# A change to a kernel

A Trainium2 kernel in raw Bass. Each change is traced through the code before it is run; then its result is given, and at the end why.

## The inputs

From the reference program:

~~~python
D_MODEL = 1024
BATCH = 1
SEQ = 256
DEPTH = 2
GRID_W = 64
CTX_LEN = 256
N_MIXERS = 2
N_SUB = 3
D_FF = 2816
MACARON_W = 0.5
NORM_EPS = 1e-6
GDN_DK = 128
GDN_DV = 128
GDN_HEADS = D_MODEL // GDN_DV
GDN_CONV = 5
GDN_CHUNK = 64
GDN_IN = 4 * D_MODEL + 4 * GDN_HEADS
DIFF_HD = 64
DIFF_VD = 2 * DIFF_HD
DIFF_HEADS = D_MODEL // DIFF_VD
DIFF_IN = 3 * D_MODEL
Q_BLOCK = 128
ROPE_BASE = 10000.0
N_GDN = (DEPTH + 1) // 2
N_DIFF = DEPTH // 2
kernel_name = 'hybrid_gdn_diffattn_macaron_dit'
F32 = jnp.float32
_drawn_inputs = setup_inputs
def setup_inputs(seed: int = 0) -> dict:
    key = jax.random.key(seed)
    ks = jax.random.split(key, 24)
    nrm = jax.random.normal
    D = D_MODEL
    dt = jnp.exp(jax.random.uniform(ks[12], (N_GDN, 2, GDN_HEADS), F32, math.log(1e-3), math.log(1e-1)))
    return {
        'x': nrm(ks[0], (BATCH, SEQ, D), F32),
        'c': nrm(ks[1], (BATCH, D), F32),
        'ctx': nrm(ks[2], (BATCH, CTX_LEN, D), F32),
        'c_ctx': nrm(ks[3], (D,), F32),
        'w_mod': nrm(ks[4], (DEPTH, D, N_SUB * 3 * D), F32) * (0.5 * D ** -0.5),
        'b_mod': nrm(ks[5], (DEPTH, N_SUB * 3 * D), F32) * 0.02,
        'norm_pre': 1.0 + 0.02 * nrm(ks[6], (DEPTH, N_SUB, D), F32),
        'norm_post': 1.0 + 0.02 * nrm(ks[7], (DEPTH, N_SUB, D), F32),
        'ffn_w_in': nrm(ks[8], (DEPTH, 2, D, 2 * D_FF), F32) * D ** -0.5,
        'ffn_w_out': nrm(ks[9], (DEPTH, 2, D_FF, D), F32) * D_FF ** -0.5,
        'gdn_w_in': nrm(ks[10], (N_GDN, D, GDN_IN), F32) * D ** -0.5,
        'gdn_conv': nrm(ks[11], (N_GDN, GDN_CONV, 3 * D), F32) * GDN_CONV ** -0.5,
        'gdn_A_log': jnp.log(jax.random.uniform(ks[13], (N_GDN, 2, GDN_HEADS), F32, 1.0, 16.0)),
        'gdn_dt_bias': dt + jnp.log(-jnp.expm1(-dt)),
        'gdn_o_gain': 1.0 + 0.02 * nrm(ks[14], (N_GDN, GDN_DV), F32),
        'gdn_w_out': nrm(ks[15], (N_GDN, D, D), F32) * D ** -0.5,
        'diff_w_in': nrm(ks[16], (N_DIFF, D, DIFF_IN), F32) * D ** -0.5,
        'diff_lambda': nrm(ks[17], (N_DIFF, 4, DIFF_HD), F32) * 0.1,
        'diff_subln': 1.0 + 0.02 * nrm(ks[18], (N_DIFF, DIFF_VD), F32),
        'diff_w_out': nrm(ks[19], (N_DIFF, D, D), F32) * D ** -0.5,
    }
def setup_inputs(seed=0):
    import zlib
    import numpy as np
    out = dict(_drawn_inputs(seed))
    spreads = {}
    factors = {'norm_pre': 4.066,
     'norm_post': 5.508,
     'gdn_o_gain': 8.0,
     'diff_lambda': 5.719,
     'diff_subln': 8.0}
    for name, (base, spread) in spreads.items():
        noise = np.random.default_rng([zlib.crc32(name.encode()), seed]).standard_normal(out[name].shape)
        drawn = base * np.exp(spread * noise) if base else spread * noise
        out[name] = __import__('jax').numpy.asarray(drawn.astype(out[name].dtype))
    for name, factor in factors.items():
        out[name] = (out[name] * factor).astype(out[name].dtype)
    return out
~~~

## The kernel

This version passes the check below. Parts that the changes do not touch are left out, as marked.

~~~python
import math
from contextlib import ExitStack, contextmanager
import numpy as np
import concourse.bass as bass
from concourse import mybir
F32 = mybir.dt.float32
ALU = mybir.AluOpType
ACT = mybir.ActivationFunctionType
AX_X = mybir.AxisListType.X
ds = bass.ds
P = 128
D = 1024
KC = D // P
LAT = 256
CTX = 256
TOK = CTX + LAT
DFF = 2816
FC = DFF // P
# ... lines 19 to 52 left out
SIDES = 2 * KC // 2
PAIRS = 3 * KC // 2
IN_FAST = 2
# ... lines 56 to 59 left out
KEY_PAIRS, VALUE_PAIRS = 2, 2
# ... lines 61 to 105 left out
    at, places = 0, {}
# ... lines 107 to 153 left out
def hybrid_backbone(nc, x, c, ctx_in, c_ctx, w_mod, b_mod, norm_pre, norm_post, ffn_w_in, ffn_w_out,
# ... lines 155 to 165 left out
    with ExitStack() as ctx:
        def sb(name, shape):
            return ctx.enter_context(nc.sbuf_tensor(name, shape, F32))
        S = {name: ctx.enter_context(nc.semaphore(name)) for name in SEMAPHORES}
        w_landed = [ctx.enter_context(nc.semaphore(f"w_landed{i}")) for i in range(SLOTS)]
        m_landed = [ctx.enter_context(nc.semaphore(f"m_landed{i}")) for i in range(MSLOTS)]
        bank = ctx.enter_context(nc.psum_tensor("bank", [P, 8, 512], F32))
# ... lines 173 to 185 left out
        lamv = sb("lamv", [P, 8])
# ... lines 187 to 285 left out
        in_s1, in_s2, in_s3, in_s4 = [flat_big[:, (3 * KC + 2 * i) * TOK:(3 * KC + 2 * i + 2) * TOK].rearrange("p (a b) -> p a b", b=LAT)
# ... lines 287 to 312 left out
        attn_x = [room[:, 6 * TOK + 48 + i * TOK:6 * TOK + 48 + (i + 1) * TOK] for i in range(2)]
# ... lines 314 to 316 left out
        value_t = [mring[:, i, :] for i in range(4)] + [room[:, 4 * TOK:6 * TOK], room[:, spare_room:spare_room + 2 * TOK]]
        value_t = [a.rearrange("p (a b) -> p a b", b=LAT) for a in value_t]
# ... lines 319 to 322 left out
        def value_part(p, v, j):
            return v_rows[:, 2 * v:2 * v + 2, (2 * p + j) * LAT:(2 * p + j + 1) * LAT]
# ... lines 325 to 381 left out
        strassen0, sums0 = 3 * SIDES + PAIRS - IN_FAST, 3 * 8 + 4
# ... lines 383 to 405 left out
        def weights(u):
            gate, up = slot(u, KC, 256), slot(u + 1, KC, 256)
            return even(gate), odd(gate), even(up), odd(up)
# ... lines 409 to 554 left out
        def _(pe):
# ... lines 556 to 668 left out
            for n, (kind, l, j) in enumerate(SUBS):
                u0, g0 = unit0[n], group0[n]
# ... lines 671 to 701 left out
                if n in SPLIT:
# ... lines 703 to 722 left out
                    def ahead_p1(j, between=None):
# ... lines 724 to 726 left out
                        b11 = weights(u0 + j // 2 * 2)[0]
# ... lines 728 to 731 left out
                    def ahead_p2(j, between=None):
# ... lines 733 to 737 left out
                        b21 = weights(u0 + j // 2 * 2)[1]
                        last = product(j, b21, j % 2, a12, False, need=(lambda k: between() if k == 1 else None) if between else None)
                        last.then_inc(S["prod2_done"], 1)
                    def pair(j, c, short=False, sum_of=None, turn_of=None):
                        jj, x, z = c % 2, c % 2, 3
                        b11, b21, b12, b22 = weights(u0 + c // 2 * 2)
# ... lines 744 to 781 left out
                    def last_two(j, c, freed):
                        jj, x, z = c % 2, c % 2, 3
                        b22 = weights(u0 + c // 2 * 2)[3]
# ... lines 785 to 826 left out
                    def out_first(p):
                        at, done = p // (KC // 2), made_o + p
                        b11 = out_weights(uo, p)[0]
# ... lines 830 to 838 left out
                    def out_last_two(p):
                        at, done = p // (KC // 2), made_o + p
                        b22, t4 = out_weights(uo, p)[3], out_weights(uo, p)[1]
# ... lines 842 to 847 left out
                    def out_rest(p, between=None):
                        at, done = p // (KC // 2), made_o + p
                        t12, b21, t3, b22 = out_weights(uo, p)
                        a11, a12, s3_, a22 = out_inputs(at)
# ... lines 852 to 891 left out
                if kind == "gdn":
# ... lines 893 to 908 left out
                    a11, a12, a21, a22 = in_sides()
# ... lines 910 to 926 left out
                    def in_pair(c):
                        i, x = c - IN_FAST, c % 2
                        b11, b21, t3, b22 = in_weights(c)
# ... lines 930 to 1107 left out
                    def new_values(h, st):
                        for d in range(2):
# ... lines 1110 to 1112 left out
                            elif d == 0:
                                if h == 0:
                                    pe.wait_ge(S["acc_freed"], gz + KC - 1 + 5)
# ... lines 1116 to 1191 left out
                    pe.wait_ge(S["y11_added"], SIDES + PAIRS - IN_FAST)
                    early_gate(1)
                    pe.wait_ge(S["y21_added"], SIDES + PAIRS - IN_FAST)
# ... lines 1195 to 1201 left out
                    pe.wait_ge(S["acc_freed"], gz + 3 + 5)
                    rounds(delta_round)
                    pe.wait_ge(S["head_closed"], HEADS + 1)
                    def out_group(at, q, v, cols):
                        r = q // 2
                        unit_wait(uo + r, uo + r)
                        if at == 0 and q < len(EARLY_BANK):
                            pe.wait_ge(S["acc_freed"], go + q + 1)
# ... lines 1210 to 1219 left out
                if kind == "diff":
                    a11, a12, a21, a22 = in_sides()
                    def key_product(p, b, w, rhs, start, done, frees=False):
                        for k in range(KC // 2):
                            last = mm(bank[:, (g0 + b) % 4, 0:LAT], w[:, k, :], rhs[:, k, :], start=start and k == 0,
                                      stop=(k == KC // 2 - 1), skip_group_check=True)
                            if k == 0 and frees:
                                last.then_inc(S["unit_started"], 1)
                            if k == 1 and done == "out4_done":
                                last.then_inc(S["acc_done"], 2)
                        last.then_inc(S[done], 1)
                    def key_pair(p, unit):
                        b11, b21, t3, b22 = unit_quarters(unit)
                        t1, t2, t4 = key_t[3 * p:3 * p + 3]
                        pe.wait_ge(S["acc_freed"], g0 + 4 + p + 1)
                        key_product(p, p, b11, a11, True, "out1_done", frees=(p == 0))
                        if p:
                            key_last_two(p - 1, unit - 1)
                            pe.wait_ge(S["y11_added"], strassen0 + p)
                        else:
                            pe.wait_ge(S["acc_freed"], g0 + 4 + 2 + 1)
                        key_product(p, 2, b21, a12, True, "out2_done")
                        pe.wait_ge(S["o1_copied"], strassen0 + p + 1)
                        pe.wait_ge(S["o_weights_made"], 4 * strassen0 + 4 * p + 4)
                        pe.wait_ge(S["o_sums_made"], sums0 + 4)
                        key_product(p, p, t2, in_s2, False, "out6_done")
                        if p:
                            pe.wait_ge(S["y21_added"], strassen0 + p)
                        else:
                            pe.wait_ge(S["acc_freed"], g0 + 4 + 3 + 1)
                        key_product(p, 3, t3, in_s3, True, "out7_done")
                        pe.wait_ge(S["o2_copied"], strassen0 + p + 1)
                        key_product(p, p, t1, in_s1, False, "out5_done")
                    def key_last_two(p, unit):
                        pe.wait_ge(S["o4_copied"], strassen0 + p + 1)
                        key_product(p, p, unit_quarters(unit)[3], in_s4, False, "out3_done")
                        pe.wait_ge(S["y22_added"], strassen0 + p + 1)
                        key_product(p, 3, key_t[3 * p + 2], a22, False, "out4_done", frees=True)
                    for part in range(2):
                        for r in range(4):
                            if part == 0 and r < 2:
                                continue
                            ux = u0 + part * 4 + r
                            unit_wait(ux, ux)
                            if part == 0:
                                key_pair(r - 2, ux)
                                continue
                            if r == 0:
                                key_last_two(KEY_PAIRS - 1, ux - 1)
                            for jj in range(2):
                                g = g0 + part * 8 + 2 * r + jj
                                if r == 0 and jj == 0:
                                    pe.wait_ge(S["y12_copied"], strassen0 + KEY_PAIRS - 1)
                                if r == 0 and jj == 1:
                                    pe.wait_ge(S["y12_copied"], strassen0 + KEY_PAIRS)
                                if r == 1 and jj == 0:
                                    pe.wait_ge(S["y11_added"], strassen0 + KEY_PAIRS)
                                if r == 1 and jj == 1:
                                    pe.wait_ge(S["y21_added"], strassen0 + KEY_PAIRS)
                                group(g, g, slot(ux, KC, 256)[:, :, jj * P:(jj + 1) * P], lambda k: hs[:, k, CTX:TOK],
# ... lines 1280 to 1282 left out
                    def scores(n, ts):
                        for t in ts:
                            for m in range(2):
                                rows = slice(m * HALF, (m + 1) * HALF)
                                if n:
                                    of("probs_done", n - 1, 4, 2 * t + m + 1)
                                mm(bank[:, 4 + 2 * t + m, :], big[rows, n, t * P:(t + 1) * P], big[rows, n + KC, :],
                                   start=True, stop=True).then_inc(S["scores_done"], 1)
                    def value_product(p, b, x, w, start, done, frees=False):
                        for t in range(2):
                            for k in range(KC // 2):
                                last = mm(bank[:, (g0 + b) % 4, t * LAT:(t + 1) * LAT], x[:, k, t * P:(t + 1) * P], w[:, k, :],
                                          start=start and t == 0 and k == 0, stop=(k == KC // 2 - 1), skip_group_check=True)
                                if t == 0 and k == 0 and frees:
                                    last.then_inc(S["unit_started"], 1)
# ... lines 1298 to 1330 stand in the diff
                            if h:
                                of("a_copied", h - 1, 2, t + 1)
                            for kt in range(NC):
                                last = turn(bank[:, 2 + t, kt * P:(kt + 1) * P], amix[:, t, kt * P:(kt + 1) * P], ident)
                            last.then_inc(S["a_turned"], 1)
                    def attend(h):
                        of("a_copied", h, 2, 2)
# ... lines 1338 to 1346 left out
                    uo, go = u0 + 12, g0 + 32
                    def out_tile(q):
                        return slot(uo + q // 2, KC, 256)[:, :, (q % 2) * P:(q % 2 + 1) * P]
                    def out_early(q):
                        of("probs_done", HEADS - 1, 4, q + 1)
                        pe.wait_ge(S["head_closed"], HEADS + 2 + EARLY_HEADS)
                        unit_wait(uo + q // 2, uo + q // 2)
                        for k in range(EARLY_HEADS):
# ... lines 1355 to 1362 stand in the diff
                        if h:
# ... lines 1364 to 1369 stand in the diff
                        else:
                            out_early(1)
                        attend(h)
                    out_early(2)
                    square_sum(HEADS - 1)
                    out_early(3)
                    pe.wait_ge(S["head_closed"], 2 * HEADS + 2)
                    def out_group(at, q, v, cols):
                        r = q // 2
                        unit_wait(uo + r, uo + r)
                        if q < 4:
                            pe.wait_ge(S["acc_freed"], go + q + 1)
# ... lines 1382 to 1421 left out
                else:
# ... lines 1423 to 1428 left out
                    for q in range(KC):
# ... lines 1430 to 1433 left out
                        if q:
                            pe.wait_ge(S["acc_freed"], go + q + 4)
                            turn_row(hs, 5, q - 1)
                    post_sum(post_event(n, 0))
                    pe.wait_ge(S["acc_freed"], go + KC + 4)
# ... lines 1439 to 1441 left out
        def _(act):
            fn = nc.scalar.activation
            steps = Steps(act, S["act_steps"])
            def inv_root(dst, src, eps, scale):
                steps.link(fn(dst, src, ACT.Ln, bias=eps, scale=scale))
                return fn(dst, dst, ACT.Exp, scale=-0.5)
# ... lines 1448 to 1469 left out
            def affine(n, v, ks, after=0):
# ... lines 1471 to 1473 left out
                for k in ks:
                    act.wait_ge(S["h_scaled"], p * 4 + k // 2 + 1)
                    fn(hs[:, k, side[v]], hs[:, k, side[v]], ACT.Identity, bias=modv[:, m, v, k:k + 1],
                       scale=pre_scale[:, n, v, k:k + 1]).then_inc(S["h_ready"], 1 + (after if k == ks[-1] else 0))
            def copy_p1(n, j):
                act.wait_ge(S["prod1_done"], SPLIT.index(n) * FC + j + 1)
                width = split_of(n)[0]
                fn(p1c[j][:, 0:width], bank[:, (group0[n] + j) % 4, 0:width], ACT.Copy).then_inc(S["p1_copied"], 1)
# ... lines 1482 to 1497 left out
            for n, (kind, l, j) in enumerate(SUBS):
                g0 = group0[n]
                if n in SPLIT:
# ... lines 1501 to 1505 left out
                    def copy_u4(j, c):
                        act.wait_ge(S["prod5_done"], before + j + 1)
                        fn(u4c[c % 2][:, 0:width], x_bank(c), ACT.Copy).then_inc(S["u4_copied"], 1)
# ... lines 1509 to 1511 left out
                    def pair(j, c, short=False):
                        if not short or c:
                            copy_u4(j - 1, c + 3)
                        if not short:
                            act.wait_ge(S["prod1_done"], before + j + 1)
                            fn(p1c[c][:, 0:width], x_bank(c), ACT.Copy).then_inc(S["p1_copied"], 1)
# ... lines 1518 to 1525 left out
                        fn(u2c[c % 2][:, 0:width], x_bank(c), ACT.Copy).then_inc(S["u2_copied"], 1)
# ... lines 1527 to 1542 left out
                if kind == "gdn":
                    def of(sem, n, per, k):
                        act.wait_ge(S[sem], n * per + k)
                    def exp_sums(n):
                        for d in range(2):
                            of("spread_done", n, 2, d + 1)
                            fn(qdec[n % 3][:, d, :], bank[:, 6 + d, :], ACT.Exp).then_inc(S["expg_done"], 1)
# ... lines 1550 to 1554 left out
                    def decays(n):
                        for d in range(2):
                            of("bounded", n, 2, d + 1)
                            fn(decay[n % 3][:, d, :], decay[n % 3][:, d, :], ACT.Exp, scale=-1.0).then_inc(S["decays_done"], 1)
# ... lines 1559 to 1565 left out
                    def gates_after(c):
                        if c == KC - 2:
# ... lines 1568 to 1575 left out
                            fn(alog[:, :], alog[:, :], ACT.Exp).then_inc(S["a_exp"], 1)
                        if c == PAIRS - 3:
# ... lines 1578 to 1581 left out
                            fn(gate_t[:, 5, :], gate_t[:, 5, :], ACT.Exp).then_inc(S["G_exp"], 1)
# ... lines 1583 to 1592 left out
                    def copy_c12(c):
                        act.wait_ge(S["out3_done"], SIDES + c - IN_FAST + 1)
                        act.wait_ge(S["conv_done"], 2 * c - 2)
                        fn(conv_in[:, 2 * (c % 2) + 1, 0, PAD:PAD + LAT], in_bank(c), ACT.Copy).then_inc(S["y12_copied"], 1)
# ... lines 1597 to 1601 left out
                    for c in range(IN_FAST, PAIRS):
                        i = c - IN_FAST
                        act.wait_ge(S["out1_done"], SIDES + i + 1)
                        if i > 1:
                            act.wait_ge(S["y11_added"], SIDES + i - 1)
                        fn(in_p1[c % 2], in_bank(c), ACT.Copy).then_inc(S["o1_copied"], 1)
                        if i == 1:
                            act.wait_ge(S["ab_done"], 1)
                            fn(ab, bank[:, 5, :], ACT.Copy).then_inc(S["narrow_copied"], 1)
# ... lines 1611 to 1613 left out
                        if c == PAIRS - 1:
                            act.wait_ge(S["qk_summed"], 4)
                            fn(sum_rows, bank[:, 4, :], ACT.Copy).then_inc(S["narrow_copied"], 1)
# ... lines 1617 to 1619 left out
                        act.wait_ge(S["out6_done"], SIDES + i + 1)
                        if i > 1:
                            act.wait_ge(S["y21_added"], SIDES + i - 1)
                        fn(in_u2[c % 2], in_bank(c), ACT.Copy).then_inc(S["o2_copied"], 1)
                        conv_silu(2 * c - 2)
                        act.wait_ge(S["out5_done"], SIDES + i + 1)
                        if i > 1:
                            act.wait_ge(S["y22_added"], SIDES + i - 1)
                        fn(in_u4[c % 2], in_bank(c), ACT.Copy).then_inc(S["o4_copied"], 1)
# ... lines 1629 to 1635 left out
                    fn(pack[:, F_ROOT, 0:HEADS * NC], k_sum, ACT.Exp, scale=0.5).then_inc(S["k_root"], 1)
# ... lines 1637 to 1640 left out
                    def gate_exp(i):
                        g = gz + i
                        act.wait_ge(S["acc_done"], g + 1)
                        if i > 1:
                            act.wait_ge(S["acc_freed"], g + 3)
                        steps.link(fn(gate_e[i % 2], bank[:, (2 + i % 2) if i > 3 else GATE_BANK[i], :], ACT.Exp, scale=-1.0))
                        steps.link(fn(gate_e[i % 2], gate_e[i % 2], ACT.Ln, bias=eps_col[:, 2:3]))
                        fn(gate_e[i % 2], gate_e[i % 2], ACT.Exp, scale=-1.0).then_inc(S["gate_exp"], 1)
# ... lines 1649 to 1678 left out
                    def copy_k(g):
                        of("k_turned", g, 1, 1)
                        fn(ktok[g % 2], bank[:, 7, :], ACT.Copy).then_inc(S["k_copied"], 1)
                    def scale_v(g):
                        of("v_turned", g, 1, 1)
                        for t in range(NC):
                            last = fn(big[:, g + 2 * KC, ch[t]], bank[:, 6, ch[t]], ACT.Copy, scale=k_root(g, t))
                        last.then_inc(S["v_scaled"], 1)
                    def scale_new(h, st):
                        for d in range(2):
                            t = WALK[d][st]
                            of("w_done", h, 2 * NC, 2 * st + d + 1)
                            if st < NC - 1:
                                fn(vs[:, d, :], bank[:, 2 + d, P:2 * P], ACT.Copy, scale=col(F_TAIL, d, t, h))
                            fn(vo[:, d, :], bank[:, 2 + d, P:2 * P], ACT.Copy, scale=col(F_BETA, d, t, h)
                               ).then_inc(S["vo_done"], 1)
                    def root_out(f):
# ... lines 1696 to 1702 left out
                        steps.link(fn(root_o, root_o, ACT.Exp, scale=-0.5))
                    def scale_out(f):
                        for t in range(NC):
                            last = fn(o_tok[:, ch[t]], bank[:, 4 + f % 2, ch[t]], ACT.Copy, scale=root_o[:, t:t + 1])
# ... lines 1707 to 1734 left out
                if kind == "diff":
                    for q in range(4):
                        g = g0 + q
                        act.wait_ge(S["acc_done"], g + 1)
                        fn(big[:, KC + q, :], bank[:, g % 4, :], ACT.Copy).then_inc(S["acc_freed"], 1)
                    def first_bank(p, cols):
                        return bank[:, (g0 + p) % 4, 0:cols]
                    def key_c12(p):
                        act.wait_ge(S["out3_done"], strassen0 + p + 1)
                        fn(big[:, KC + 5 + 2 * p, 0:LAT], first_bank(p, LAT), ACT.Copy).then_inc(S["y12_copied"], 1)
                    for p in range(KEY_PAIRS):
                        at = strassen0 + p
                        act.wait_ge(S["out1_done"], at + 1)
                        fn(attn_x[0][:, p * LAT:(p + 1) * LAT], first_bank(p, LAT), ACT.Copy).then_inc(S["o1_copied"], 1)
                        if p:
                            key_c12(p - 1)
                        act.wait_ge(S["out6_done"], at + 1)
                        fn(attn_x[1][:, p * LAT:(p + 1) * LAT], first_bank(p, LAT), ACT.Copy).then_inc(S["o2_copied"], 1)
                        act.wait_ge(S["out5_done"], at + 1)
                        fn(attn_x[2][:, p * LAT:(p + 1) * LAT], first_bank(p, LAT), ACT.Copy).then_inc(S["o4_copied"], 1)
                    key_c12(KEY_PAIRS - 1)
                    for q in range(KC):
                        g = g0 + KC + q
# ... lines 1758 to 1765 stand in the diff
                        st = stat[n % 2]
                        for k in ks:
# ... lines 1768 to 1789 stand in the diff
                            if h:
                                of("attn_done", h - 1, 1, 1)
                            fn(at_[:, :, t * P:(t + 1) * P], bank[:, 2 + t, :].rearrange("p (k q) -> p k q", k=NC),
                               ACT.Copy).then_inc(S["a_copied"], 1)
                    def leave(h):
                        of("attn_done", h, 1, 1)
                        if h > 1:
                            act.wait_ge(S["head_closed"], h + (HEADS + 1))
                        fn(oat[h % 2], bank[:, h % 2, 0:LAT], ACT.Copy, scale=lamv[:, 6:7])
# ... lines 1799 to 1803 left out
                    for h in range(HEADS):
# ... lines 1805 to 1809 left out
                        if more:
                            exps(h + 1, range(4))
# ... lines 1812 to 1814 left out
                def evacuate(at, q, v):
# ... lines 1816 to 1828 left out
                    fn(hs[:, chunk, side[v]], acc, ACT.Copy, scale=post_scale[:, n, v, chunk:chunk + 1]
                       ).then_inc(S["acc_freed"], 1)
# ... lines 1831 to 1835 left out
                if n in FAST:
# ... lines 1837 to 1839 left out
                    def squared(p, q):
# ... lines 1841 to 1846 left out
                        last = fn(hs[:, q, side[v]], hs[:, q, side[v]], ACT.Copy, scale=post_scale[:, n, v, q:q + 1])
                        if p == SIDES - 2 and q % 2 == 0:
                            last.then_inc(S["acc_freed"], 13)
                        if p == SIDES - 1:
                            last.then_inc(S["acc_freed"], 2 if q % 2 else 1)
                    for p in range(SIDES + 1):
                        done = made_o + p
                        if p < SIDES:
                            act.wait_ge(S["out1_done"], done + 1)
                            if p > 1:
                                act.wait_ge(S["y11_added"], done - 1)
                            fn(o1c[p % 2], out_bank(p), ACT.Copy).then_inc(S["o1_copied"], 1)
                        if p == 6:
                            x_squares(ahead, 1, (2, 3))
                        if p:
                            v, r = 1 - (p - 1) // (KC // 2), (p - 1) % (KC // 2)
                            act.wait_ge(S["out3_done"], done)
                            fn(hs[:, 2 * r, side[v].start:side[v].start + P], out_bank(p - 1), ACT.Copy).then_inc(S["y12_copied"], 1)
                            act.wait_ge(S["y12_copied"], done)
                            act.wait_ge(S["y22_added"], done)
                            squared(p - 1, 2 * r)
                            act.wait_ge(S["y21_added"], done)
                            squared(p - 1, 2 * r + 1)
                        if p < SIDES:
                            act.wait_ge(S["out6_done"], done + 1)
                            if p > 1:
                                act.wait_ge(S["y21_added"], done - 1)
                            fn(o2c[p % 2], out_bank(p), ACT.Copy).then_inc(S["o2_copied"], 1)
# ... lines 1875 to 1882 left out
                            act.wait_ge(S["out5_done"], done + 1)
                            if p > 1:
                                act.wait_ge(S["y22_added"], done - 1)
                            fn(o4c[p % 2], out_bank(p), ACT.Copy).then_inc(S["o4_copied"], 1)
# ... lines 1887 to 1927 left out
        def _(dve):
# ... lines 1929 to 1934 left out
            v_.memset(lamv[:, 7:8], 0.0).then_inc(S["m_summed"], 1)
# ... lines 1936 to 2037 left out
            def weight_sum(fast, half, unit, t):
                u = unit0[SPLIT[fast]]
                made = fast * FC * 2 + unit * 2
                b11, b21, b12, b22 = weights(u + 2 * half)
# ... lines 2042 to 2055 left out
            def in_weight_sum(c, t):
                i, unit = c - IN_FAST, in_unit(c)
                s, made = unit % SLOTS, 4 * (SIDES + c - IN_FAST)
                b11, b21, b12, b22 = in_weights(c)
                t1, t2, t4 = in_t1[c % 2], in_t2[c % 2], in_t4[c % 2]
# ... lines 2061 to 2109 left out
            for n, (kind, l, j) in enumerate(SUBS):
                g0 = group0[n]
                if n in SPLIT:
                    fast = SPLIT.index(n)
                    before, u0 = fast * FC, unit0[n]
# ... lines 2115 to 2196 left out
                if n in FAST:
# ... lines 2198 to 2201 left out
                    def out_weight_3(p):
                        b11, b21, b12, b22 = out_weights(uo, p)
                        out_landed(p, 1)
                        v_.tensor_tensor(b12, b22, b12, ALU.subtract).then_inc(S["o_weights_made"], 1)
                    def out_weight_2(p):
                        b11, b21, t3, b22 = out_weights(uo, p)
# ... lines 2208 to 2211 left out
                    def out_weight_4(p):
                        t2, b21, t3, b22 = out_weights(uo, p)
# ... lines 2214 to 2216 left out
                    def out_weight_1(p):
                        t2, t4, t3, b22 = out_weights(uo, p)
# ... lines 2219 to 2221 left out
                    def out_sums(at, which):
                        a11, a12, a21, a22 = out_inputs(at)
# ... lines 2224 to 2273 left out
                if kind == "gdn":
# ... lines 2275 to 2278 left out
                    a11, a12, a21, a22 = in_sides()
# ... lines 2280 to 2481 left out
                    def gate_scale(i):
                        of("gate_exp", i, 1, 1)
                        v_.scalar_tensor_tensor(big[:, 3 * KC + i, :], bank[:, (2 + i % 2) if i > 3 else GATE_BANK[i], :],
                                                cond_col[:, 16:17], gate_e[i % 2], ALU.mult, ALU.mult).then_inc(S["acc_freed"], 1)
# ... lines 2486 to 2535 left out
                if kind == "diff":
                    def rotary(i):
                        x = rotated_tile(i)
                        if 4 <= i < KC:
                            dve.wait_ge(S["y22_added" if i % 2 else "y21_added"], strassen0 + (i - 4) // 2 + 1)
                        else:
                            dve.wait_ge(S["acc_freed"], g0 + i + 1 + 4)
# ... lines 2543 to 2545 left out
                        v_.tensor_tensor(x, rtmp[i % 2], rtmp2[i % 2], ALU.add).then_inc(S["rotated"], 1)
                    a11, a12, a21, a22 = in_sides()
                    dve.wait_ge(S["h_ready"], (pre_event(4, 0) + 1) * KC)
                    v_.tensor_tensor(in_s1, a21, a22, ALU.add).then_inc(S["o_sums_made"], 1)
                    v_.tensor_tensor(in_s3, a11, a21, ALU.subtract).then_inc(S["o_sums_made"], 1)
                    dve.wait_ge(S["o_sums_made"], sums0 + 1)
                    v_.tensor_tensor(in_s2, in_s1, a11, ALU.subtract).then_inc(S["o_sums_made"], 1)
                    dve.wait_ge(S["o_sums_made"], sums0 + 3)
                    v_.tensor_tensor(in_s4, a12, in_s2, ALU.subtract).then_inc(S["o_sums_made"], 1)
                    def attn_weights(p, units, quarters_, ts):
                        made = 4 * (strassen0 + p)
                        b11, b21, b12, b22 = quarters_
                        t1, t2, t4 = ts
# ... lines 2559 to 2561 left out
                        v_.tensor_tensor(t1, b12, b11, ALU.subtract).then_inc(S["o_weights_made"], 1)
                        dve.wait_ge(S["o_weights_made"], made + 1)
                        v_.tensor_tensor(t2, b22, t1, ALU.subtract).then_inc(S["o_weights_made"], 1)
                        dve.wait_ge(S["o_weights_made"], made + 2)
                        v_.tensor_tensor(t4, b21, t2, ALU.subtract).then_inc(S["o_weights_made"], 1)
                        dve.wait_ge(S["o_weights_made"], made + 3)
                        v_.tensor_tensor(b12, b22, b12, ALU.subtract).then_inc(S["o_weights_made"], 1)
# ... lines 2569 to 2571 left out
                    def value_weights(p):
                        unit = unit0[n] + 8 + 2 * p
                        if p:
                            dve.wait_ge(S["out4_done"], strassen0 + KEY_PAIRS)
                        attn_weights(KEY_PAIRS + p, (unit, unit + 1), weights(unit), value_t[3 * p:3 * p + 3])
                    def key_sum(p, which):
                        x, done, added, j, v, b = {11: (0, "out2_done", "y11_added", 0, 0, 2), 22: (2, "out7_done", "y22_added", 1, 1, 3),
                                                   21: (1, "out4_done", "y21_added", 0, 1, 3)}[which]
                        dve.wait_ge(S[("o1_copied", "o2_copied", "o4_copied")[x]], strassen0 + p + 1)
                        dve.wait_ge(S[done], strassen0 + p + 1)
                        v_.tensor_tensor(big[:, KC + 4 + 2 * p + j, v * LAT:(v + 1) * LAT], attn_x[x][:, p * LAT:(p + 1) * LAT],
                                         bank[:, (g0 + b) % 4, 0:LAT], ALU.add).then_inc(S[added], 1)
                    def value_sum(p, which):
                        x, done, added, j, v, b = {11: (0, "out2_done", "y11_added", 0, 0, 2), 22: (2, "out7_done", "y22_added", 1, 1, 3),
                                                   21: (1, "out4_done", "y21_added", 0, 1, 3)}[which]
                        at = strassen0 + KEY_PAIRS + p
                        dve.wait_ge(S[("o1_copied", "o2_copied", "o4_copied")[x]], at + 1)
                        dve.wait_ge(S[done], at + 1)
                        v_.tensor_tensor(value_part(p, v, j), attn_x[x].rearrange("p (t e) -> p t e", t=2),
# ... lines 2591 to 2597 left out
                    for p in range(KEY_PAIRS):
                        for which in (11, 22, 21):
                            key_sum(p, which)
                        if p:
                            dve.wait_ge(S["y12_copied"], strassen0 + KEY_PAIRS)
                            dve.wait_ge(S["y21_added"], strassen0 + KEY_PAIRS)
                            v_.memset(lamv[:, 7:8], 0.0).then_inc(S["acc_freed"], 4)
# ... lines 2605 to 2611 left out
                    lp = lam_row[:, :].rearrange("p (a b c) -> p a b c", a=2, b=2)
                    steps.link(v_.tensor_tensor(lam_prod[:, :, :], lp[:, :, 0, :], lp[:, :, 1, :], ALU.mult))
                    v_.tensor_reduce(lamv[:, 0:2], lam_prod[:, :, :], axis=AX_X, op=ALU.add).then_inc(S["lam_exp"], 1)
                    dve.wait_ge(S["lam_exp"], 2)
                    steps.link(v_.tensor_tensor(lamv[:, 4:5], lamv[:, 3:4], lamv[:, 2:3], ALU.subtract))
                    v_.tensor_scalar(lamv[:, 5:6], lamv[:, 4:5], -LAM_INIT, None, ALU.add)
                    v_.tensor_scalar(lamv[:, 6:7], cond_col[:, 17:18], 1.0 - LAM_INIT, None, ALU.mult
# ... lines 2619 to 2627 stand in the diff
                                             ).then_inc(S["max_done"], 1)
                    def mix(h):
                        st, pr = stat[h % 2], probs[h % 2]
                        for t in range(2):
                            of("probs_done", h, 4, 2 * t + 2)
                            steps.link(v_.reciprocal(st[:, 12 + 2 * t:14 + 2 * t], st[:, 8 + 2 * t:10 + 2 * t]))
                            steps.did(v_.tensor_scalar(st[:, 16 + t:17 + t], st[:, 13 + 2 * t:14 + 2 * t], lamv[:, 5:6], None, ALU.mult))
                            if h:
                                of("a_turned", h - 1, 2, t + 1)
                            steps.link(v_.tensor_scalar(amix[:, t, :], pr[:, 2 * t, :], st[:, 12 + 2 * t:13 + 2 * t], None, ALU.mult))
                            v_.scalar_tensor_tensor(amix[:, t, :], pr[:, 2 * t + 1, :], st[:, 16 + t:17 + t], amix[:, t, :],
                                                    ALU.mult, ALU.add).then_inc(S["mixed_done"], 1)
                    value_sum(0, 11)
                    value_weights(1)
# ... lines 2642 to 2649 stand in the diff
                        maxima(h)
                        mix(h)
                    go = g0 + 32
                if kind != "ffn":
                    dve.wait_ge(S["head_closed"], HEADS + 1 if kind == "gdn" else 2 * HEADS + 2)
                def add_square(q, v):
# ... lines 2656 to 2785 left out
~~~

## The check

Each version is built for the chip and then run in the instruction-level simulator with its race detector on. The run must end, and the outputs must be finite and agree with the reference within bounds. A version can fail by a data race, a semaphore race, a deadlock, NaN or inf, wrong values, a read of memory that it has not written, or a refusal by the build. The simulator fills memory that was never written with NaN and refuses most reads of bytes that still belong to an earlier tile.

## Change 1, to the kernel above

~~~diff
--- before.py
+++ after.py
@@ -1298,33 +1298,47 @@
                                 if t == 0 and k == 1 and p == VALUE_PAIRS - 1 and done == "out4_done":
                                     last.then_inc(S["acc_done"], 16)
                         last.then_inc(S[done], 1)
-                    for p in range(VALUE_PAIRS):
+                    def value_first(p):
                         ux, at = u0 + 8 + 2 * p, strassen0 + KEY_PAIRS + p
-                        b11, b21, t3, b22 = weights(ux)
-                        t1, t2, t4 = value_t[3 * p:3 * p + 3]
                         unit_wait(ux, ux)
-                        if p == 0:
-                            for b in range(4):
-                                pe.wait_ge(S["acc_freed"], g0 + 16 + b + 1)
-                        value_product(p, p, a11, b11, True, "out1_done", frees=(p == 0))
+                        pe.wait_ge(S["acc_freed"], g0 + 16 + p + 1)
+                        value_product(p, p, a11, weights(ux)[0], True, "out1_done", frees=(p == 0))
+                    def value_second(p):
+                        ux, at = u0 + 8 + 2 * p, strassen0 + KEY_PAIRS + p
                         if p:
                             pe.wait_ge(S["y11_added"], at)
-                        value_product(p, 2, a12, b21, True, "out2_done")
+                        else:
+                            pe.wait_ge(S["acc_freed"], g0 + 16 + 2 + 1)
+                        value_product(p, 2, a12, weights(ux)[1], True, "out2_done")
                         pe.wait_ge(S["o1_copied"], at + 1)
                         pe.wait_ge(S["o_weights_made"], 4 * at + 4)
-                        value_product(p, p, in_s2, t2, False, "out6_done", frees=True)
-                        if p == VALUE_PAIRS - 1:
-                            pe.wait_ge(S["rotated"], 2 * KC)
-                            scores(0, (0, 1))
+                        value_product(p, p, in_s2, value_t[3 * p + 1], False, "out6_done", frees=True)
+                    def value_third(p):
+                        ux, at = u0 + 8 + 2 * p, strassen0 + KEY_PAIRS + p
                         if p:
                             pe.wait_ge(S["y21_added"], at)
-                        value_product(p, 3, in_s3, t3, True, "out7_done")
+                        else:
+                            pe.wait_ge(S["acc_freed"], g0 + 16 + 3 + 1)
+                        value_product(p, 3, in_s3, weights(ux)[2], True, "out7_done")
                         pe.wait_ge(S["o2_copied"], at + 1)
-                        value_product(p, p, in_s1, t1, False, "out5_done")
+                        value_product(p, p, in_s1, value_t[3 * p], False, "out5_done")
+                    def value_last(p):
+                        ux, at = u0 + 8 + 2 * p, strassen0 + KEY_PAIRS + p
                         pe.wait_ge(S["o4_copied"], at + 1)
-                        value_product(p, p, in_s4, b22, False, "out3_done")
+                        value_product(p, p, in_s4, weights(ux)[3], False, "out3_done")
                         pe.wait_ge(S["y22_added"], at + 1)
-                        value_product(p, 3, a22, t4, False, "out4_done", frees=True)
+                        value_product(p, 3, a22, value_t[3 * p + 2], False, "out4_done", frees=True)
+                    value_first(0)
+                    value_second(0)
+                    value_third(0)
+                    value_first(1)
+                    value_last(0)
+                    value_second(1)
+                    pe.wait_ge(S["rotated"], 2 * KC)
+                    scores(0, (0,))
+                    value_third(1)
+                    scores(0, (1,))
+                    value_last(1)
                     def turn_weights(h):
                         for t in range(2):
                             of("mixed_done", h, 2, t + 1)
@@ -1355,8 +1369,6 @@
                             last = mm(bank[:, 4 + q, 0:LAT], out_tile(q)[:, k, :], big[:, 3 * KC + k, 0:LAT],
                                       start=(k == 0), stop=False, skip_group_check=True)
                     pe.wait_ge(S["head_closed"], HEADS + 2)
-                    pe.wait_ge(S["acc_freed"], g0 + 32 + 4)
-                    pe.wait_ge(S["y21_added"], strassen0 + KEY_PAIRS + VALUE_PAIRS)
                     for h in range(HEADS):
                         if h + 1 < HEADS:
                             scores(h + 1, (0,))
@@ -1364,6 +1376,9 @@
                             square_sum(h - 1)
                         if h + 1 == HEADS:
                             out_early(0)
+                        if h == 0:
+                            pe.wait_ge(S["acc_freed"], g0 + 32 + 4)
+                            pe.wait_ge(S["y21_added"], strassen0 + KEY_PAIRS + VALUE_PAIRS)
                         turn_weights(h)
                         if h + 1 < HEADS:
                             scores(h + 1, (1,))
@@ -1758,8 +1773,6 @@
                         act.wait_ge(S["acc_done"], g + 1)
                         fn(big[:, q, 0:LAT], bank[:, g % 4, 0:LAT], ACT.Copy).then_inc(S["acc_freed"], 1)
                     nc.scalar.preload_act_table_set("natural_log_exp_and_others")
-                    act.wait_ge(S["lam_exp"], 1)
-                    fn(lamv[:, 2:4], lamv[:, 0:2], ACT.Exp).then_inc(S["lam_exp"], 1)
                     def of(sem, n, per, k):
                         act.wait_ge(S[sem], n * per + k)
                     def exps(n, ks):
@@ -1768,22 +1781,28 @@
                             of("max_done", n, 4, k + 1)
                             fn(probs[n % 2][:, k, :], bank[:, 4 + k, :], ACT.Exp, bias=st[:, 4 + k:5 + k], scale=HALF ** -0.5,
                                accum_out=st[:, 8 + k:9 + k]).then_inc(S["probs_done"], 1)
-                    for p in range(VALUE_PAIRS):
+                    def value_copy(p, i):
                         at = strassen0 + KEY_PAIRS + p
-                        x = first_bank(p, TOK)
-                        act.wait_ge(S["out1_done"], at + 1)
-                        act.wait_ge(S["y11_added"], at)
-                        fn(attn_x[0], x, ACT.Copy).then_inc(S["o1_copied"], 1)
-                        act.wait_ge(S["out6_done"], at + 1)
-                        act.wait_ge(S["y21_added"], at)
-                        fn(attn_x[1], x, ACT.Copy).then_inc(S["o2_copied"], 1)
-                        if p == VALUE_PAIRS - 1:
-                            exps(0, range(4))
-                        act.wait_ge(S["out5_done"], at + 1)
-                        act.wait_ge(S["y22_added"], at)
-                        fn(attn_x[2], x, ACT.Copy).then_inc(S["o4_copied"], 1)
-                        act.wait_ge(S["out3_done"], at + 1)
-                        fn(value_part(p, 0, 1), x.rearrange("p (t e) -> p t e", t=2), ACT.Copy).then_inc(S["acc_freed"], 8)
+                        done, taken, copied = (("out1_done", "y11_added", "o1_copied"), ("out6_done", "y21_added", "o2_copied"),
+                                               ("out5_done", "y22_added", "o4_copied"))[i]
+                        act.wait_ge(S[done], at + 1)
+                        act.wait_ge(S[taken], at)
+                        fn(attn_x[i], first_bank(p, TOK), ACT.Copy).then_inc(S[copied], 1)
+                    def value_c12(p):
+                        act.wait_ge(S["out3_done"], strassen0 + KEY_PAIRS + p + 1)
+                        fn(value_part(p, 0, 1), first_bank(p, TOK).rearrange("p (t e) -> p t e", t=2), ACT.Copy).then_inc(S["acc_freed"], 8)
+                    value_copy(0, 0)
+                    act.wait_ge(S["lam_exp"], 1)
+                    fn(lamv[:, 2:4], lamv[:, 0:2], ACT.Exp).then_inc(S["lam_exp"], 1)
+                    value_copy(0, 1)
+                    value_copy(0, 2)
+                    value_copy(1, 0)
+                    value_c12(0)
+                    value_copy(1, 1)
+                    exps(0, (0, 1))
+                    value_copy(1, 2)
+                    exps(0, (2, 3))
+                    value_c12(1)
                     def copy_a(h, ts):
                         for t in ts:
                             of("a_turned", h, 2, t + 1)
@@ -2619,9 +2638,9 @@
                                      ).then_inc(S["head_closed"], 1)
                     def of(sem, n, per, k):
                         dve.wait_ge(S[sem], n * per + k)
-                    def maxima(n):
+                    def maxima(n, ks=range(4)):
                         st = stat[n % 2]
-                        for k in range(4):
+                        for k in ks:
                             of("scores_done", n, 4, k + 1)
                             steps.link(v_.reduce_max(st[:, k:k + 1], bank[:, 4 + k, :], AX_X))
                             v_.tensor_scalar(st[:, 4 + k:5 + k], st[:, k:k + 1], -HALF ** -0.5, None, ALU.mult
@@ -2642,8 +2661,9 @@
                     value_sum(0, 22)
                     value_sum(0, 21)
                     value_sum(1, 11)
-                    maxima(0)
+                    maxima(0, (0, 1))
                     value_sum(1, 22)
+                    maxima(0, (2, 3))
                     mix(0)
                     value_sum(1, 21)
                     for h in range(1, HEADS):
~~~

### Trace

1. Hunks in order.
- PE values: the one loop over `p` becomes `value_first/second/third/last`, called 0f, 0s, 0t, 1f, 0l, 1s, scores t=0, 1t, scores t=1, 1l. This touches banks `(g0+p)%4`, `(g0+2)%4`, `(g0+3)%4` and 4 to 7.
- PE head loop: the waits on `acc_freed` g0+36 and `y21_added` strassen0+4 move behind `scores(1,(0,))`.
- ACT: the lambda `Exp` moves behind the first value copy, and the copies, `exps` and C12 copies are reordered.
- DVE: `maxima(0)` is split around `value_sum(1,22)`.

2. Are the `acc_freed` waits strong enough? The diff section runs with an offset of 4: `rotary` waits `g0+i+1+4` for group g0+i. A wait of g0+17+p therefore needs group g0+12+p free, and that group used bank `(g0+p)%4`. The waits g0+19 and g0+20 cover banks (g0+2)%4 and (g0+3)%4. The base after the first four groups is g0+8. The DVE memset adds 4 and the eight query copies add 8, giving g0+20. Without the memset the count stops at g0+16, so g0+17 needs the memset and five copies. The removed loop waited for the same four values. `value_c12(0)` adds 8 only after `out3_done` of pair 0, which PE issues after all these waits. No wait can be met by that 8.

3. Banks, pair 0 against pair 1 (at = strassen0+2, then +3).
- 1f writes bank (g0+1)%4 with `start=True`. Pair 0 uses (g0)%4, (g0+2)%4 and (g0+3)%4, so 1f clears no bits of the open group in (g0)%4, and 0l can still accumulate there.
- 1s overwrites bank (g0+2)%4 after `y11_added` ≥ strassen0+3, i.e. after `value_sum(0,11)` read it.
- 0l writes out4 to (g0+3)%4 after `y22_added` ≥ strassen0+3.
- 1t overwrites (g0+3)%4 after `y21_added` ≥ strassen0+3, the sum that reads out4.
- Each accumulating product into a copied bank still waits for its `o1_copied`, `o2_copied` or `o4_copied`.

4. Are the `attn_x` buffers overwritten early? `value_copy(1,0)` waits `y11_added` ≥ strassen0+3, the reader of `attn_x[0]`. `attn_x[1]` is read by sum 21 and guarded by `y21_added`, which that sum raises. `attn_x[2]` is read by sum 22, and its own wait is `y22_added`. The old loop had the same pairs of waits, and the new order keeps copy i=1 before i=2.

5. Weight slots: `unit_wait(u0+10)` now precedes the `unit_started` increment of out4 pair 0. Could the transfer of unit u0+10 need that increment? DVE runs `value_weights(1)`, which reads units u0+10 and u0+11, before `value_sum(0,22)`. PE waits for that sum before out4 of pair 0. Those units therefore had to land without that increment in the passing order too. The order of increments (0 out1, 0 out6, 0 out4, 1 out6, 1 out4) is unchanged. Out4's increment sits on its first matmul, after out3 read the slot; by the Trainium skill's tensor engine page, matmuls complete in program order.

6. Deadlock walk.
- PE 0f needs ACT query copies and the DVE memset. ACT copy(0,0) then runs, needing `y11_added` ≥ strassen0+2 from `key_sum(1,11)`.
- ACT waits `lam_exp` ≥ 1 and raises 2. DVE passes, then does sum(0,11), weights(1) and sum(0,22), which needs out7(0) and `o4_copied`.
- PE 0s, 0t and 1f need none of pair 0's later sums. ACT copies (0,1), (0,2), then (1,0) on out1(1), which PE issues before 0l.
- PE 0l needs `o4_copied` and sum(0,22), both available. ACT C12(0) and DVE sum(0,21) follow.
- PE 1s gives out2(1). Copy(1,0) is already possible, so out6(1) follows. DVE sum(1,11) runs, then maxima 0 and 1 on `scores_done` 1 and 2.
- ACT copy(1,1) precedes `exps(0,(0,1))`, so PE 1t gets `o2_copied`. DVE sum(1,22) needs out7(1), issued before scores t=1.
- Scores t=1 gives counts 3 and 4, then maxima 2 and 3. ACT copy(1,2) comes before `exps(0,(2,3))`, which needs those maxima. PE 1l needs `o4_copied` and sum(1,22), both earlier.
- DVE `mix(0)` needs `probs_done` 4, raised before C12(1). Sum(1,21) then closes the section. No cycle appears.

7. Moved head-loop waits: `scores(1,(0,))` writes banks 4 and 5. It waits `probs_done` ≥ 1 and ≥ 2, so head 0's exponentials have read them, and each followed its `max_done`. Its operands `big[.,1,.]` and `big[.,1+KC,.]` are covered by `rotated` ≥ 2*KC. `turn_weights(0)` writes banks 2 and 3. The moved waits stand before it: `acc_freed` g0+36 = 20+8+8 above g0, plus the last `value_sum`. `attend(0)` is later still. `square_sum` does not run at h=0.

8. Lambda `Exp`: it reads `lamv[:,0:2]` after `lam_exp` ≥ 1, and DVE reads columns 2 and 3 after ≥ 2. Columns 2:4 do not touch the memsets of 7:8. Did the old place also hold back copy(0,0), which writes `attn_x[0]`? It did wait for `lam_prod` and whatever DVE did before it. The places of `lam_row`, `lam_prod` and `rtmp` are left out, so an overlap with `room[6*TOK+48...]` is not shown. `key_sum` reads of that buffer stay covered by `y11_added` ≥ strassen0+2. The printed names are separate ones.

9. Maxima split: k values 0,1 then 2,3, the same `stat[0]` columns, `max_done` still rising in order. `exps` waits k+1 in the same order, and `mix(0)` comes after both. The default `ks=range(4)` keeps the calls in the loop.

10. Forecast: no printed line gives a race, a cycle or a stale read. The riskiest new access is out1 of pair 1 into (g0+1)%4 while pair 0's group is open; it closes on `acc_freed` ≥ g0+18 and on the separate bank. The residue is the unseen layout behind step 8. The version should pass.

Verdict before the run: it passes the check (chance of passing: 85 in 100).

### Result

The version passed the check. It also gave the right result on a Trainium2 chip.

## Why change 1 passed

A near version failed with a data race:

~~~text
PsumBankConflict: PSUM bank conflict (core 0): PE WRITE(bank) and the earlier Activation READ(bank) both use PSUM bank 2, partitions 0-31, and nothing orders them: the earlier instruction is Activation instruction #1341 and engine PE is only synchronized with Activation instructions through #1340.
Prior Instruction I-11667 : ACT Activation out=[dt.float32@big_set+8960:[[16384, 128], [1024, 2], [1, 256]]] in=[dt.float32@bank_set+1024:[[4096, 128], [1, 512]], 0, 1, 0] func=ActivationFunctionType.Copy  update:S[acc_freed]+=8
[cut]
~~~

From that version to this one:

~~~diff
--- before.py
+++ after.py
@@ -1378,4 +1378,5 @@
                             out_early(0)
                         if h == 0:
+                            pe.wait_ge(S["acc_freed"], g0 + 32 + 4)
                             pe.wait_ge(S["y21_added"], strassen0 + KEY_PAIRS + VALUE_PAIRS)
                         turn_weights(h)
@@ -1384,6 +1385,4 @@
                         else:
                             out_early(1)
-                        if h == 0:
-                            pe.wait_ge(S["acc_freed"], g0 + 32 + 4)
                         attend(h)
                     out_early(2)
~~~

The weakest place is the first write of `turn_weights(0)`, into PSUM bank 2. The near version's message names an ACT Copy from `bank_set+1024`. 1024/512 is bank 2, and the output in two blocks of 256 with `S[acc_freed]+=8` marks it as a `value_c12` copy. It is `value_c12(1)`, reading `first_bank(1, TOK)`, because `value_c12(0)` stands before the `exps` that PE is already synchronized with through `mix(0)`. So `(g0 + 1) % 4` is 2. The PE writer is not named in the message; it is likely the transpose into `bank[:, 2 + t, ...]` at t = 0.

`turn_weights(0)` itself waits for `mixed_done`. At t = 0 that shows only `probs_done` 2; the `y21_added` wait before it is for `value_sum(1, 21)`, which follows `mix(0)`; `mix(0)` needs `probs_done` 4, and ACT raises it in `exps(0, (2, 3))`, directly before `value_c12(1)`. The `y21_added` chain stops one ACT instruction short: the message says PE is synchronized through #1340 while the read is #1341.

Here `pe.wait_ge(S["acc_freed"], g0 + 32 + 4)` stands before `turn_weights(h)`. The count is g0+20 before the values, then 8 per `value_c12`, so g0+36 requires the second copy. The near version had this wait only before `attend(h)`. The old kernel had it before the whole head loop. The deciding rule, that two engines must be ordered on one PSUM bank and quadrant, is in the Trainium skill's PSUM page and in the message. The near version on a chip: not run.

The trace in hindsight. Step 7 decided it: banks 2 and 3 are written by `turn_weights(0)`, the moved waits stand before it, and 20+8+8 gives g0+36. Step 6 noted that `probs_done` 4 is "raised before C12(1)", exactly the gap the near version fell into, but the two facts were not joined. Step 10 picked another access as riskiest, out1 of pair 1, which its own wait for g0+18 closes. Step 8 rested on left-out layout of `lam_prod` and `lam_row`, and step 5 partly on the unprinted slot transfers. The pass settles both for the simulator, and the chip's right result agrees for that run.

To carry over. When a wait is moved later past PE work, map each skipped PSUM write to its physical bank and check that the remaining semaphores cover the last reader itself, rather than an earlier instruction on the reader's queue.
